# A change to a kernel

A Trainium2 kernel in raw Bass. Each change is traced through the code before it is run; then its result is given, and at the end why.

## The inputs

From the reference program:

~~~python
D_MODEL = 1024
BATCH = 1
SEQ = 512
DEPTH = 1
GRID_W = 64
CTX_LEN = 256
EPS = 1e-6
ROPE_BASE = 10000.0
Q_BLOCK = 128
N_MOD = 6
S5_WIDTH = D_MODEL // 4
S5_GROUP = 16
S5_GROUPS = S5_WIDTH // S5_GROUP
S5_STATE = 64
S5_DT_MIN = 0.001
S5_DT_MAX = 0.1
DIFF_HEADS = 4
DIFF_HEAD_DIM = 64
DIFF_V_DIM = 2 * DIFF_HEAD_DIM
DIFF_QK_WIDTH = DIFF_HEADS * 2 * DIFF_HEAD_DIM
DIFF_WIDTH = DIFF_HEADS * DIFF_V_DIM
DIFF_SCALE = DIFF_HEAD_DIM ** -0.5
MLA_HEADS = 4
MLA_Q_RANK = D_MODEL // 4
MLA_KV_RANK = D_MODEL // 8
MLA_NOPE = 64
MLA_ROPE = 32
MLA_V = 64
MLA_WIDTH = MLA_HEADS * MLA_V
MLA_SCALE = (MLA_NOPE + MLA_ROPE) ** -0.5
MIX_WIDTH = S5_WIDTH + DIFF_WIDTH + MLA_WIDTH
IN_SIZES = (S5_WIDTH, DIFF_QK_WIDTH, DIFF_QK_WIDTH, DIFF_WIDTH, MLA_Q_RANK, MLA_KV_RANK, MLA_ROPE)
IN_WIDTH = sum(IN_SIZES)
MOE_GROUPS = 4
MOE_PER_GROUP = 8
MOE_EXPERTS = MOE_GROUPS * MOE_PER_GROUP
MOE_TOP_K = 2
MOE_HIDDEN = D_MODEL // 2
kernel_name = "hybrid_s5_diffattn_mla_hmoe_dit"
~~~

The reference program's inputs, by name, type and shape:

~~~text
x: float32 [1, 512, 1024]
c: float32 [1, 1024]
ctx: float32 [1, 256, 1024]
c_ctx: float32 [1024]
w_mod: float32 [1, 1024, 6144]
b_mod: float32 [1, 6144]
norm_mix_g: float32 [1, 1024]
norm_ffn_g: float32 [1, 1024]
w_in: float32 [1, 1024, 2208]
s5_a_re: float32 [1, 2, 16, 64]
s5_a_im: float32 [1, 2, 16, 64]
s5_log_step: float32 [1, 2, 16]
s5_b_re: float32 [1, 2, 16, 64, 16]
s5_b_im: float32 [1, 2, 16, 64, 16]
s5_c_re: float32 [1, 2, 16, 16, 64]
s5_c_im: float32 [1, 2, 16, 16, 64]
s5_d: float32 [1, 256]
s5_w_glu: float32 [1, 256, 256]
s5_b_glu: float32 [1, 256]
diff_lambda: float32 [1, 4, 64]
diff_subln_g: float32 [1, 128]
mla_q_norm_g: float32 [1, 256]
mla_w_uq: float32 [1, 256, 384]
mla_kv_norm_g: float32 [1, 128]
mla_w_ukv: float32 [1, 128, 512]
w_out: float32 [1, 1024, 1024]
moe_w_group: float32 [1, 1024, 4]
moe_b_group: float32 [1, 4]
moe_w_router: float32 [1, 1024, 32]
moe_b_router: float32 [1, 32]
moe_w1: float32 [1, 32, 1024, 512]
moe_w3: float32 [1, 32, 1024, 512]
moe_w2: float32 [1, 32, 512, 1024]
final_norm_g: float32 [1024]
~~~

## The kernel

This version passes the check below. Parts that the changes do not touch are left out, as marked.

~~~python
import math
from contextlib import ExitStack
import concourse.bass as bass
from concourse import mybir
F32 = mybir.dt.float32
I32 = mybir.dt.int32
ALU = mybir.AluOpType
ACT = mybir.ActivationFunctionType
AX = mybir.AxisListType
P = 128
D = 1024
KD = D // P
# ... lines 13 to 28 left out
MH, MN, MR, MV = 4, 64, 32, 64
MQ = MN + MR
QRANK, KVRANK = 256, 128
# ... lines 32 to 52 left out
def build(nc, a, out):
    ctx = ExitStack()
    sems = {}
    def sem(name):
        if name not in sems:
            sems[name] = ctx.enter_context(nc.semaphore(name))
        return sems[name]
# ... lines 60 to 68 left out
    with ctx:
# ... lines 70 to 96 left out
        sml = sb("sml", [P, 512])
# ... lines 98 to 106 left out
        epsb = sb("epsb", [P, 1])
# ... lines 108 to 154 left out
        YT = S5R[:, 6400:7424].rearrange("p (h j c) -> p h j c", h=2, j=CH)
        YG = S5R[:, 7424:8448].rearrange("p (h j c) -> p h j c", h=2, j=CH)
        yt1 = S5R[:, 8448:9472].rearrange("p (h j c) -> p h j c", h=2, j=CH)
        LP = MP[:, 6928:7072].rearrange("p (r q k) -> p r q k", r=2, q=NPAIR)
        EM = MP[:, 7072:7144].rearrange("p (q k) -> p q k", q=NPAIR)
        BBar = ZR[:, 0:512].rearrange("p (r q m) -> p r q m", r=2, q=NPAIR)
        XN = QKV[:, 0:4096].rearrange("p (t d) -> p t d", t=NLT)
        lane1 = QKV[:, 6144:7168].rearrange("p (k t l) -> p k t l", k=TOPK, t=NLT)
        blk1 = QKV[:, 7168:7168 + 3 * NLT * NBLK].rearrange("p (t c b) -> p t c b", t=NLT, c=3)
        blk_of = [blk1[:, :, 0:2, :], S5Z[:, 11520:11520 + 2 * NLT * NBLK].rearrange("p (t c b) -> p t c b", t=NLT, c=2)]
        picked = lane1[:, 0].rearrange("p t l -> p (t l)")[:, 0:TOPK * NLT * NE].rearrange("p (k t e) -> p k t e", k=TOPK, t=NLT)
        GF = QKV[:, 4096:5120]
        fng = QKV[:, 5120:6144]
        ot1 = QKV[:, 6144:7168]
        hfT = HTR[:, 0:4096].rearrange("p (k t) -> p k t", k=KD)
        xhf = S5R[:, 0:4096].rearrange("p (t d) -> p t d", t=NLT)
        hg = MP[:, 6144:7168]
        hgT = QKV[:, 7168:8192].rearrange("p (k s) -> p k s", k=KD)
        ysb = QKV[:, 6144:7168]
        hid = GM[:, 0:512]
        hidT = GM[:, 512:1024].rearrange("p (k s) -> p k s", k=4)
        sg = wglu[:, :, :].rearrange("p k n -> p (k n)")
        rt = S5Z[:, 8192:11520]
        logit = rt[:, 0:144].rearrange("p (t e) -> p t e", t=NLT)
        rev = rt[:, 912:912 + NE]
        mask = rt[:, 144:272].rearrange("p (t e) -> p t e", t=NLT)
        oneh = rt[:, 272:528].rearrange("p (k t e) -> p k t e", k=TOPK, t=NLT)
        emsk = rt[:, 528:656].rearrange("p (t e) -> p t e", t=NLT)
        ra = rt[:, 656:784].rearrange("p (t e) -> p t e", t=NLT)
        rb = rt[:, 784:912].rearrange("p (t e) -> p t e", t=NLT)
        tri_inc, tri128 = rt[:, 1000:1032], rt[:, 1032:1064]
        fb_b, hb_b = rt[:, 1064:1192], rt[:, 1320:1448]
        fqh, endv, tots = rt[:, 2304:2307], rt[:, 2308:2311], rt[:, 2312:2315]
        nbt, left = rt[:, 1196:1200], rt[:, 1448:1449]
        cmpf, cmpq, cmph = rt[:, 1740:1740 + NBLK], rt[:, 2320:2320 + NBLK], rt[:, 1200:1200 + NBLK]
        triI128, rest128 = rt[:, 1504:1536], rt[:, 1536:1568]
        tdb, opp128, qb_b = rt[:, 2384:2512], rt[:, 2512:2544], rt[:, 2544:2672]
        cum = rt[:, 1640:1736].rearrange("p (t e) -> p t e", t=NLT - 1)
        virt, three, less1, kk, not_q, is_h, not_f, in_mix, in_q, quart, vw, vq = (
            rt[:, (1800 if i < 4 else 2424) + 64 * i:(1800 if i < 4 else 2424) + 64 * i + NBLK] for i in range(12))
        n3q, nq, n3f, end_q, n_fq, n_all, cq, cf = (rt[:, 2060 + i:2061 + i] for i in range(8))
        wexp, last2, lanes = rt[:, 1568:1569], rt[:, 1570:1571], rt[:, 3200:3328]
        goh = rt[:, 1260:1276].rearrange("p (t g) -> p t g", t=NLT)
        gra = rt[:, 1276:1292].rearrange("p (t g) -> p t g", t=NLT)
        gidxf = rt[:, 1292:1308].rearrange("p (t g) -> p t g", t=NLT)
        junk = S5R[:, 8960:9984]
        junk2 = HTR[:, 4096:5120]
        rp = MP[:, 5648:6672].rearrange("p (i n) -> p i n", i=4)
        jk = MP[:, 6672:6928]
        wts = sb("wts", [P, 8, NLT])
        fcp = sb("fcp", [P, 2, KD])
        yk_of = [buf[:, 2048 * i:2048 * i + 2048].rearrange("p (k d) -> p k d", k=TOPK) for buf in (MP, HTR) for i in range(2)]
        def dram(name, shape, dt=F32):
            return nc.dram_tensor(name, shape, dt).ap()
        u_d = dram("u_d", [2 * P, CH, NCH])
        k_d = dram("k_d", [P, 2, KW])
        y_d = dram("y_d", [2 * P, CH, NCL])
        xh_d = dram("xh_d", [LAT, D])
        pair_d = dram("pair_d", [TOPK * LAT + 1, D])
        perm_d = dram("perm_d", [2, D])
        plan, slot_of = stream_plan()
        NL = len(plan)
        at = {what: n for n, what in enumerate(plan)}
        KH = KD // 2
        wbuf = [x.rearrange("p (m n) -> p m n", m=3) for x in (BIG[:, 0:12288], BIG[:, 12288:24576], S5Z[:, 0:12288])]
        def w13(side):
            return wbuf[side][:, 0:2].rearrange("p m (k h) -> p m k h", k=KD)
        def w2s(side):
            return wbuf[side][:, 2].rearrange("p (k d) -> p k d", k=4)
        def wslot(n, width=512):
            return W[:, slot_of[n], 0:KD * width].rearrange("p (k n) -> p k n", k=KD)
        def mslot(n):
            return W[:, slot_of[n], :].rearrange("p (k n) -> p k n", k=2)
        def before_in_slot(n):
            same = [m for m in range(n) if slot_of[m] == slot_of[n]]
            return same[-1] if same else None
        U_ORDER = (0, 2, 1, 3)
        ztiles = [("u", h) for h in U_ORDER]
        ztiles += [("q", t) for t in range(NCT, NT)] + [("k", t) for t in range(NT)] + [("m", t) for t in range(NT)]
# ... lines 234 to 240 stand in the diff
        unit0 = {b: min(u for u, (bb, _) in enumerate(units) if bb == b) for b in range(len(blocks))}
        NHD = DH + MH
        first_u = lambda b: unit0[b]
        last_u = lambda b: unit0[b] + (1 if blocks[b][0] == "d" else 0)
        ND = 2 * DH * NLT
        def unit_row(u):
            at0 = 1024 * (u % 3) if u < ND else 1024 * (u % 2)
            return PS[:, at0:at0 + TOK]
        val_steps = {4 * hd + 4 + i: (hd, (2 * i, 2 * i + 1)) for hd in range(DH) for i in range(3)}
        sq_at = {4 * h + 7 + h // 3: h for h in range(DH)}
        RMS_AT, DIAG_AT = 21, 22
        root_at = {23 + h: h for h in range(DH)}
        wide_at = {1: (M_G, 0), 2: (M_G, 1)}
        def turned_n(b):
            return 2 * b + 2 if blocks[b][0] == "d" else b + 1 + DH * NLT
        b7_order = [("wide", M_G, 0), ("wide", M_G, 1)]
        b7_order += [what for h in range(DH) for what in (("o", h), ("ss", h))]
        b7_order += [("root", h) for h in range(DH)]
        b7_order += [("wide", F_G, 0), ("wide", F_G, 1)]
        b7_n = {what: n for n, what in enumerate(b7_order)}
        def used(n):
            what = plan[n]
            if what[0] == "out":
                return sem("op"), NLT * (what[1] + 1)
            if what[0] == "in":
                kind = "uqkvm"[[Z_Q - S5W, Z_Q, Z_K, Z_V, Z_M].index(what[1])]
                return sem("z"), max(i for w, i in zi.items() if w[0] == kind) + 1
            return sem("mod_used"), KD // 2 * what[1] + what[2] + 1
        block = ctx.enter_context(nc.Block())
        @block.sync
        def _(sp):
            sp.dma_start(rows[R_C:R_C + 8], a["c"][0].rearrange("(r e) -> r e", e=P)).then_inc(sem("c_in"), 16)
            sp.dma_start(rows[R_CC:R_CC + 8], a["c_ctx"].rearrange("(r e) -> r e", e=P)).then_inc(sem("c_in"), 16)
            def load_tokens(t):
                src = a["ctx"][0, t * P:(t + 1) * P, :] if t < NCT else a["x"][0, (t - NCT) * P:(t - NCT + 1) * P, :]
                sp.dma_start(xs[:, t, :], src).then_inc(sem(f"tile_in{t}"), 16)
            for n, what in enumerate(plan):
                if n == 2:
                    for t in range(NT):
                        load_tokens(t)
                if before_in_slot(n) is not None:
                    sp.wait_ge(*used(before_in_slot(n)))
                if what[0] == "mod":
                    _, g, r = what
                    src = a["w_mod"][0][2 * P * r:2 * P * (r + 1), 2048 * g:2048 * (g + 1)]
                    sp.dma_start(mslot(n), src.rearrange("(k p) n -> p k n", p=P)).then_inc(sem(f"ring_in{slot_of[n]}"), 16)
                    continue
                if what[0] == "in":
                    src = a["w_in"][0][:, what[1]:what[1] + what[2]]
                else:
                    src = a["w_out"][0][:, 512 * what[1]:512 * (what[1] + 1)]
                sp.dma_start(wslot(n, src.shape[1]), src.rearrange("(k p) n -> p k n", p=P)).then_inc(
                    sem(f"ring_in{slot_of[n]}"), 16)
            sp.wait_ge(sem("scores"), ND)
            for t in range(NLT):
                sp.dma_start(XN[:, t, :], a["x"][0, t * P:(t + 1) * P, :]).then_inc(sem("xr_in"), 16)
            sp.dma_start(GF, a["b_mod"][0][F_G * D:(F_G + 1) * D].partition_broadcast(P)).then_inc(sem("gf_in"), 16)
            sp.wait_ge(sem("b7"), b7_n[("o", DH - 1)] + 1)
            sp.dma_start(fng, a["final_norm_g"].partition_broadcast(P)).then_inc(sem("fng_in"), 16)
            def load13(e, side, m, piece):
                src = a["moe_w1" if m == 0 else "moe_w3"][0]
                src = src[e:e + 1] if isinstance(e, int) else src[bass.ds(e, 1)]
                src = src.rearrange("e (p k) n -> p (e k) n", k=KD)[:, KH * piece:KH * (piece + 1), :]
                sp.dma_start(w13(side)[:, m, KH * piece:KH * (piece + 1), :], src).then_inc(sem(f"w13_in{piece}{side}"), 16)
            def load2(e, side):
                src = a["moe_w2"][0]
                src = src[e:e + 1] if isinstance(e, int) else src[bass.ds(e, 1)]
                sp.dma_start(w2s(side).rearrange("p (m f) d -> p m (f d)", m=2),
                             src.rearrange("e (m p f) n -> p (e m) (f n)", m=2, f=2)).then_inc(sem(f"w2_in{side}"), 16)
            slot_free = [max(n for n in range(NL) if slot_of[n] == m) for m in range(RING)]
            sp.wait_ge(*used(slot_free[1]))
            load13(NE - 1, 0, 1, 0)
            load13(NE - 1, 0, 1, 1)
            sp.wait_ge(sem("o_l"), 2)
            sp.wait_ge(sem("b7_free"), len(b7_order))
            sp.wait_ge(sem("rms"), 1)
            load13(0, 2, 1, 0)
            load13(0, 2, 1, 1)
            sp.wait_ge(*used(slot_free[2]))
# ... lines 320 to 370 left out
        def _(pool):
# ... lines 372 to 374 left out
            st(pool.memset(epsb[:, :], EPS))
# ... lines 376 to 399 left out
            pool.memset(epsb[:, :], EPS).then_inc(sem("consts"), 1)
# ... lines 401 to 503 left out
        def _(pe):
# ... lines 505 to 567 left out
            def turn_tile(w):
                n = ti[w]
                pe.wait_ge(sem("qr"), n + 1)
                if n >= 2:
                    pe.wait_ge(sem("turned_out"), n if turns[n - 1] == ("kr", 0) else n - 1)
# ... lines 573 to 585 left out
            def turn_rope():
                n = ti[("kr", 0)]
                pe.wait_ge(sem("qr"), n + 1)
                pe.wait_ge(sem("turned_out"), n)
                for t in range(NT):
                    ins = tr(PS[0:MR, 2048 + t * P:2048 + (t + 1) * P], KR[:, t, :], ident)
                ins.then_inc(sem("turned"), 1)
# ... lines 593 to 662 left out
                    ins.then_inc(sem("bu"), 1)
            def s5_outputs(d):
                pe.wait_ge(sem("hh"), d + 1)
                k0, c0 = (1, NCC - 1) if d == 0 else (0, NCC + 1)
                if d == 1:
                    pe.wait_ge(sem("yacc"), 2)
                if d == 1:
                    pe.wait_ge(sem("t_in"), 16 * CH)
                    for q in range(NPAIR):
                        for g2 in range(2):
                            mm(bank(7 - g2, NCL, q * NCL), TPL[:, 2 * q + g2, :], UU[:, 2 * q + g2, NCC:NCH],
                               start=(q == 0), stop=False, skip_group_check=True)
                for r in range(2):
                    for q in range(NPAIR):
                        for g2 in range(2):
                            s = slice(NS * g2, NS * g2 + NS)
                            ins = mm(bank(7 - g2, NCL, q * NCL), CL[s, r, q, k0:k0 + CH, :].rearrange("p k n -> p (k n)"),
                                     HH[s, r, q, c0:c0 + NCL], start=(d == 0 and r == 0 and q == 0), stop=(r == 1),
                                     skip_group_check=True)
                            if r == 1 and q == NPAIR - 1:
                                ins.then_inc(sem("yy"), 1)
            def gated():
                pe.wait_ge(sem("yg"), 1)
                pe.wait_ge(sem("small_in"), 16 * 8)
                for mo in range(2):
                    dst = z_bank(("g", mo))
                    for k in range(2):
                        ins = mm(dst, wglu[:, k, mo * P:(mo + 1) * P], YG[:, k].rearrange("p j c -> p (j c)"),
                                 start=(k == 0), stop=(k == 1))
                    ins.then_inc(sem("z"), 1)
            project("q", 2)
            s5_kernel(0)
            project("q", 3)
            s5_turn(0)
            project("q", 4)
            s5_inputs(0, 0)
            turn_tile(("q", 2))
            turn_tile(("q", 3))
            s5_inputs(0, 1)
            project("q", 5)
            project("k", 0)
            project("k", 1)
            turn_tile(("q", 4))
            s5_outputs(0)
            turn_tile(("q", 5))
            turn_tile(("k", 0))
            project("k", 2)
            turn_tile(("k", 1))
            project("k", 3)
            turn_tile(("k", 2))
            project("k", 4)
            turn_tile(("k", 3))
            project("k", 5)
            project("m", 0)
            turn_tile(("k", 4))
            s5_kernel(1)
            project("m", 1)
            project("m", 2)
            turn_tile(("k", 5))
            s5_turn(1)
            turn_tile(("m", 0))
            s5_inputs(1, 0)
            turn_tile(("m", 1))
            s5_inputs(1, 1)
            project("m", 3)
            project("m", 4)
            project("m", 5)
            project("v", 0)
            turn_tile(("m", 2))
            s5_outputs(1)
            project("v", 1)
            turn_tile(("m", 3))
            pe.wait_ge(sem("yacc"), 4)
            mod_rows(1, 0, 6)
            project("v", 2)
            turn_tile(("m", 4))
            mod_rows(1, 1, 6)
            project("v", 3)
            turn_tile(("m", 5))
# ... lines 742 to 748 stand in the diff
            project("uq", 4)
            turn_tile(("uq", 3))
# ... lines 751 to 756 stand in the diff
            project("uq", 5)
            project_latent("kn", 0)
            project_latent("kn", 1)
            turn_tile(("uq", 5))
            mod_rows(2, 2, 7)
            project_latent("kn", 2)
            project_latent("kn", 3)
            project_latent("nv", 0)
            mod_rows(2, 3, 7)
            project_latent("nv", 1)
            project_latent("nv", 2)
            turn_mod(2, 7)
            pe.wait_ge(sem("turned_out"), len(turns))
            pe.wait_ge(sem("z_free"), len(ztiles))
            pe.wait_ge(sem("s5_mix"), 2)
            pe.wait_ge(sem("modc"), 3)
            def scores(u):
                b, m = units[u]
                kind, h, t = blocks[b]
                if u >= 3:
                    pe.wait_ge(sem("probs"), u - 2 if u < ND else u - 1)
                if kind == "d":
                    s, kt, qt = slice(DHD * m, DHD * m + DHD), KT, QT
                else:
                    s, kt, qt = slice(0, MQ), MKT, MQT
                row = unit_row(u)
                for k0, kn in ((0, 512), (512, TOK - 512)):
                    ins = mm(row[:, k0:k0 + kn], qt[s, h, t * P:(t + 1) * P], kt[s, h, k0:k0 + kn], start=True, stop=True)
                ins.then_inc(sem("scores"), 1)
            def turn_probs(b, dst, ks):
                for i, k in enumerate(ks):
                    kind, h, t = blocks[b]
                    src = pbuf[:, 2 * (b % 2) + (1 if kind == "d" else 0), :]
                    ins = tr(PS[:, dst + i * P:dst + (i + 1) * P], src[:, k * P:(k + 1) * P], ident)
                return ins
            def turn_first(b):
                pe.wait_ge(sem("pc"), b + 1)
                if b >= 1:
                    pe.wait_ge(sem("pt_out"), 2 * b)
                turn_probs(b, 512 * 6, range(4)).then_inc(sem("pt"), 1)
            def turn_rest(b):
                pe.wait_ge(sem("pt_out"), 2 * b + 1)
                turn_probs(b, 512 * 6, range(4, NT)).then_inc(sem("pt"), 1)
            def turn_whole(b):
                pe.wait_ge(sem("pc"), b + 1)
                pe.wait_ge(sem("pt_out"), turned_n(b - 1))
                turn_probs(b, 512 * 4, range(NT)).then_inc(sem("pt"), 1)
            def bank7(what):
                if b7_n[what] >= 1:
                    pe.wait_ge(sem("b7_free"), b7_n[what])
            def values(hd, ks):
                if ks[0] == 0:
                    pe.wait_ge(sem("pt_out"), turned_n(4 * hd + 3))
                    bank7(("o", hd))
                for k in ks:
                    ins = mm(bank(7), VV[:, k, hd * P:(hd + 1) * P], pT[:, hd % 2, k, :], start=(k == 0), stop=(k == NT - 1))
                if ks[-1] == NT - 1:
                    ins.then_inc(sem("b7"), 1)
            def pair_values(hd, c):
                for k in range(NT):
                    for j in range(2):
                        v0 = MV * (hd - DH - 1 + j)
                        ins = mm(PS[MV * j:MV * j + MV, 3072:3584][:, c], MVV[:, k, v0:v0 + MV], pT[:, j, k, c],
                                 start=(k == 0), stop=(k == NT - 1))
                return ins
            def squares(h):
                bank7(("ss", h))
                pe.wait_ge(sem("sq"), h + 1)
                for t in range(NLT):
                    ins = mm(bank(7, 1, t), sq[:, t * P:(t + 1) * P], ones[:, 0:1], start=True, stop=True)
                ins.then_inc(sem("b7"), 1)
            def roots(h):
                bank7(("root", h))
                pe.wait_ge(sem("diag"), h + 1)
                mm(bank(7), ones, sq, start=True, stop=True).then_inc(sem("b7"), 1)
            def wide(term, half):
                bank7(("wide", term, half))
                q = 32 * (2 * (term % 2) + half)
                mm(bank(7), ones[q:q + 1, :], modrow_of[term // 2][q:q + 1, :], start=True, stop=True).then_inc(sem("b7"), 1)
# ... lines 836 to 1037 left out
        def _(act):
# ... lines 1039 to 1057 left out
            def root_ms(src, n, dst, what, jnk):
                ajk(A(jnk, src, ACT.Square, accum_out=dst))
                ajk.settle()
                A(dst, dst, ACT.Sqrt, scale=1.0 / n, bias=epsb[:, 0:1]).then_inc(sem(what), 1)
# ... lines 1062 to 1067 left out
            act.wait_ge(sem("turns"), 1)
# ... lines 1069 to 1090 left out
                for r in range(2):
                    src = ang[r][:, 0:NPAIR * (NPOW + NCH)].rearrange("p (q m) -> p q m", q=NPAIR)
                    A(LP[:, r], src[:, :, 0:NPOW], ACT.Sin, scale=TWO_PI_DOWN)
                    A(ECS[:, r], src[:, :, NPOW:], ACT.Sin, scale=TWO_PI_DOWN)
                A(EM, EM, ACT.Exp).then_inc(sem("tabs"), 1)
            def turn_out(w):
                n = ti[w]
                act.wait_ge(sem("turned"), n + 1)
                kind, t = w
                b = 4 + n % 2
                src = bank(b).rearrange("p (h t) -> p h t", h=4)
                lt = slice((t - NCT) * P, (t - NCT + 1) * P)
                tok = slice(t * P, (t + 1) * P)
                if kind == "q":
                    ins = A(QT[:, :, lt], src, ACT.Copy, scale=DSCALE)
                elif kind == "k":
                    ins = A(KT[:, :, tok], src, ACT.Copy)
                elif kind == "uq":
                    ins = A(MQT[0:MQ, :, lt], src[0:MQ], ACT.Copy, scale=MSCALE)
                elif kind == "kr":
                    act.wait_ge(sem("y_out"), 16 * CH)
                    for h in range(MH):
                        ins = A(MKT[MN:MQ, h, :], PS[0:MR, 2048:2048 + TOK], ACT.Copy)
                else:
                    if t >= NCT:
                        for j in range(2):
                            A(CQT[:, j, lt], src[:, j], ACT.Copy, scale=cols[:, R_QN + j:R_QN + j + 1])
                    ins = A(CKVT[:, tok], src[:, 2], ACT.Copy, scale=cols[:, R_KVN:R_KVN + 1])
                ins.then_inc(sem("turned_out"), 1)
            def s5_evac_kernel(d):
                act.wait_ge(sem("kk"), d + 1)
                taps = bank(6, 2 * P).rearrange("p (c m) -> p c m", c=2)
                if d == 0:
                    A(ksb[:, :, 7 * GRP:], taps, ACT.Copy).then_inc(sem("ksb"), 1)
                else:
                    A(ksb[:, :, 0:7 * GRP], taps[:, :, 0:7 * GRP], ACT.Copy).then_inc(sem("ksb"), 1)
            def s5_evac_turned(d):
                for c in range(4):
                    act.wait_ge(sem("pb_t"), 4 * d + c + 1)
                    A(PBT[:, c // 2, 4 * (c % 2):4 * (c % 2) + 4].rearrange("p q s -> p (q s)"), bank(6 + c % 2), ACT.Copy).then_inc(
                        sem("pbt"), 1)
            def squares_of_m(t):
                act.wait_ge(sem("z"), zi[("m", t)] + 1)
                src = bank(zi[("m", t)] % 4)
                if t >= NCT:
                    ajk(A(jk[:, 0:QRANK], src[:, 0:QRANK], ACT.Square, accum_out=sml[:, 16 + t:17 + t]))
                    ajk.settle()
                ajk(A(jk[:, 0:KVRANK], src[:, QRANK:QRANK + KVRANK], ACT.Square, accum_out=sml[:, 24 + t:25 + t]))
                ajk.settle()
                if t >= NCT:
                    A(sml[:, 16 + t:17 + t], sml[:, 16 + t:17 + t], ACT.Sqrt, scale=1.0 / QRANK, bias=epsb[:, 0:1])
                A(sml[:, 24 + t:25 + t], sml[:, 24 + t:25 + t], ACT.Sqrt, scale=1.0 / KVRANK, bias=epsb[:, 0:1]).then_inc(
                    sem("m_ms"), 1)
            s5_tables(0)
            s5_evac_kernel(0)
            s5_evac_turned(0)
            turn_out(("q", 2))
            turn_out(("q", 3))
            turn_out(("q", 4))
            turn_out(("q", 5))
            turn_out(("k", 0))
            turn_out(("k", 1))
            s5_tables(1)
            turn_out(("k", 2))
            turn_out(("k", 3))
            turn_out(("k", 4))
            s5_evac_kernel(1)
            squares_of_m(0)
            squares_of_m(1)
            squares_of_m(2)
            turn_out(("k", 5))
            s5_evac_turned(1)
            act.wait_ge(sem("k_out"), 16)
            turn_out(("m", 0))
            turn_out(("m", 1))
            squares_of_m(3)
            squares_of_m(4)
            squares_of_m(5)
            turn_out(("m", 2))
# ... lines 1170 to 1176 stand in the diff
            turn_out(("uq", 2))
            turn_out(("uq", 3))
            for mo in range(2):
# ... lines 1180 to 1185 stand in the diff
            def probs(u):
                b, m = units[u]
                if m == 0 and b >= 2:
                    act.wait_ge(sem("pt"), turned_n(b - 2))
                act.wait_ge(sem("nmax"), u + 1)
                A(pbuf[:, 2 * (b % 2) + m, :], unit_row(u), ACT.Exp, bias=sml[:, 64 + u:65 + u],
                  accum_out=sml[:, 160 + u:161 + u]).then_inc(sem("probs"), 1)
            def probs_out(b, src0, ks, n):
                kind, h, t = blocks[b]
                hd = b // 4
                if hd >= 2 and t == 0:
                    if hd - 2 < DH:
                        act.wait_ge(sem("b7"), b7_n[("o", hd - 2)] + 1)
                    if hd >= DH + 2:
                        act.wait_ge(sem("o_l"), 1)
                act.wait_ge(sem("pt"), n)
                A(pT[:, hd % 2, ks.start:ks.stop, t * P:(t + 1) * P],
                  PS[:, src0:src0 + len(ks) * P].rearrange("p (k q) -> p k q", k=len(ks)), ACT.Copy).then_inc(sem("pt_out"), 1)
            def head_out(h):
                act.wait_ge(sem("b7"), b7_n[("o", h)] + 1)
                A(mix[:, 2 + h, :], bank(7), ACT.Copy).then_inc(sem("b7_free"), 1)
                if h >= 1:
                    act.wait_ge(sem("b7"), b7_n[("ss", h - 1)] + 1)
                act.wait_ge(sem("b7_free"), b7_n[("o", h)] + 1)
                A(sq, mix[:, 2 + h, :], ACT.Square).then_inc(sem("sq"), 1)
            def pair_out(i):
                act.wait_ge(sem("o_l"), i + 1)
                A(mix[:, 6 + i, :], bank(6), ACT.Copy).then_inc(sem("b6_free"), 1)
            heads_out = {4 * h + 6: h for h in range(DH)}
            NBD = DH * NLT
            probs(0)
            probs(1)
            for b in range(NBD):
                probs(first_u(b + 1))
                probs_out(b, 512 * 6, range(4), 2 * b + 1)
                if b + 1 < NBD:
                    probs(last_u(b + 1))
                probs_out(b, 512 * 6, range(4, NT), 2 * b + 2)
                if b in heads_out:
                    head_out(heads_out[b])
            for b in range(NBD, len(blocks)):
                if b + 1 < len(blocks):
                    probs(unit0[b + 1])
                probs_out(b, 512 * 4, range(NT), turned_n(b))
                if b in heads_out:
                    head_out(heads_out[b])
                if b == 4 * (DH + 2):
                    pair_out(0)
                if b == RMS_AT:
                    act.wait_ge(sem("ssq"), DH)
                    A(ssq, ssq, ACT.Sqrt, scale=1.0 / P).then_inc(sem("rms"), 1)
            pair_out(1)
            act.wait_ge(sem("gfc"), 1)
            for t in range(NLT):
                act.wait_ge(sem("xn"), NLT + t + 1)
                root_ms(XN[:, t, :], D, sml[:, 32 + t:33 + t], "xn_ms", junk2)
                if t >= 1:
                    for t2 in ([t - 1] if t < NLT - 1 else [t - 1, t]):
                        act.wait_ge(sem("xhf_tr"), t2 + 1)
                        for k in range(4):
                            ins = A(hfT[:, k, t2 * P:(t2 + 1) * P], bank(4 + 2 * (t2 % 2), P, k * P), ACT.Identity,
                                    scale=gfc[:, k:k + 1], bias=modc[:, 8 * F_SH + k, 0:1])
                        ins.then_inc(sem("hfT_a"), 1)
            act.wait_ge(sem("g_in"), 1)
            A(gra, gra, ACT.Exp).then_inc(sem("g_exp"), 1)
            act.wait_ge(sem("e_in"), 1)
            A(wts[:, 4, :], wts[:, 4, :], ACT.Exp).then_inc(sem("e_exp"), 1)
            act.wait_ge(sem("ends"), 1)
            for b in range(2):
                A(lanes.rearrange("p (h a c b) -> p b h a c", h=2, a=8, b=2)[:, b],
                  bank(4, P).rearrange("p (h b c a) -> p b h a c", h=2, b=2, a=8)[:, b], ACT.Copy).then_inc(sem("e_exp"), 1)
            act.wait_ge(sem("routed"), 1)
            act.wait_ge(sem("perm_in"), 16)
            mixed = act.value_load(btab[0:1, NBLK:NBLK + 1], min_val=0, max_val=NTRI) + 1
            small = act.value_load(btab[0:1, NBLK + 1:NBLK + 2], min_val=0, max_val=NTRI) + 2
            last = act.value_load(btab[0:1, NBLK + 2:NBLK + 3], min_val=0, max_val=NTRI) + 3
            def rows_T(b):
                act.wait_ge(sem("hg_tr"), b + 1)
                for k in range(4):
# ... lines 1265 to 1306 left out
        def _(dve):
# ... lines 1308 to 1346 left out
            cp(sml[:, 501:502], epsb[:, :]).then_inc(sem("turns"), 1)
# ... lines 1348 to 1396 left out
            cp(sml[:, 500:501], epsb[:, :]).then_inc(sem("gmc"), 1)
# ... lines 1398 to 1422 left out
            def s5_setup(d, between=lambda i: None):
# ... lines 1424 to 1435 left out
                cp(sml[:, 502:503], epsb[:, :]).then_inc(sem("ang"), 1)
# ... lines 1437 to 1499 left out
                cp(sml[:, 504:505], epsb[:, :]).then_inc(sem("cl"), 1)
                between(2)
                times_powers([PB[:, 0], PB[:, 1]], bb, k0, CH, False)
                cp(sml[:, 503:504], epsb[:, :]).then_inc(sem("pb"), 1)
# ... lines 1504 to 1508 left out
            def s5_scan(d):
# ... lines 1510 to 1547 left out
                cp(sml[:, 505:506], epsb[:, :]).then_inc(sem("hh"), 1)
# ... lines 1549 to 1558 left out
                even, odd = src.rearrange("p h (f two) -> p h f two", two=2)[:, :, :, 0], \
                    src.rearrange("p h (f two) -> p h f two", two=2)[:, :, :, 1]
                de, do = dst.rearrange("p h (f two) -> p h f two", two=2)[:, :, :, 0], \
                    dst.rearrange("p h (f two) -> p h f two", two=2)[:, :, :, 1]
                c, s = (bc(turn[:, i, t, f0:f0 + nf], nh, 1) for i in (1, 2))
                r = [rp[:, i, 0:nh * nf].rearrange("p (h f) -> p h f", h=nh) for i in range(4)]
                st(tt(r[0], even, c, ALU.mult))
                st(tt(r[1], odd, s, ALU.mult))
                st(tt(r[2], even, s, ALU.mult))
                st(tt(r[3], odd, c, ALU.mult))
                st.settle()
                st(tt(de, r[0], r[1], ALU.subtract))
                st(tt(do, r[2], r[3], ALU.add))
                st.settle()
            def evacuate(w):
                kind, t = w
                dve.wait_ge(sem("z"), zi[w] + 1)
                src = bank(zi[w] % 4)
                n = ti.get(w)
                if n is not None:
                    if n >= 2:
                        dve.wait_ge(sem("turned"), n - 1)
                    dst = QR[:, n % 2, :]
                lt = t - NCT
                if kind in ("q", "k"):
                    if t >= NCT:
                        rope(dst.rearrange("p (h f) -> p h f", h=2 * DH), src.rearrange("p (h f) -> p h f", h=2 * DH),
                             2 * DH, DHD // 2, lt, 0)
                    else:
                        st(cp(dst, src))
                elif kind == "v":
                    st(cp(VV[:, t, :], src))
                elif kind == "m":
                    dve.wait_ge(sem("m_ms"), t + 1)
                    if t >= NCT:
                        st(V.reciprocal(sml[:, 16 + t:17 + t], sml[:, 16 + t:17 + t]))
                    st(V.reciprocal(sml[:, 24 + t:25 + t], sml[:, 24 + t:25 + t]))
                    st.settle()
                    if t >= NCT:
                        st(ts(dst[:, 0:QRANK], src[:, 0:QRANK], sml[:, 16 + t:17 + t], None, ALU.mult))
                    st(ts(dst[:, QRANK:QRANK + KVRANK], src[:, QRANK:QRANK + KVRANK], sml[:, 24 + t:25 + t], None, ALU.mult))
                    kr = src[:, QRANK + KVRANK:QRANK + KVRANK + MR]
                    if t >= NCT:
                        rope(KR[:, t:t + 1, :], kr.unsqueeze(1), 1, MR // 2, lt, 32)
                    else:
                        st(cp(KR[:, t, :], kr))
                elif kind == "uq":
                    s3 = src[:, 0:MH * MQ].rearrange("p (h f) -> p h f", h=MH)
                    d3 = dst[:, 0:MH * MQ].rearrange("p (h f) -> p h f", h=MH)
                    st(cp(d3[:, :, 0:MN], s3[:, :, 0:MN]))
                    rope(d3[:, :, MN:], s3[:, :, MN:], MH, MR // 2, lt, 32)
                elif kind == "kn":
                    pr, half = divmod(t, 2)
                    t0, nt = (0, 512) if half == 0 else (512, TOK - 512)
                    for g in range(2):
                        st(cp(MKT[0:MN, 2 * pr + g, t0:t0 + nt], src[MN * g:MN * (g + 1), 0:nt]))
                else:
                    st(cp(MVV[:, 2 * t:2 * t + 2, :].rearrange("p t e -> p (t e)"), src))
                st.settle()
                if n is not None:
                    cp(sml[:, 506:507], epsb[:, :]).then_inc(sem("qr"), 1)
                cp(sml[:, 507:508], epsb[:, :]).then_inc(sem("z_free"), 1)
            s5_setup(0, lambda i: (evacuate_u(i), evacuate_u(3) if i == 2 else None))
            dve.wait_ge(sem("rope_t"), 2)
            evacuate(("q", 2))
            evacuate(("q", 3))
            s5_scan(0)
            evacuate(("q", 4))
            evacuate(("q", 5))
            evacuate(("k", 0))
            evacuate(("k", 1))
            s5_add(0)
            s5_setup(1, lambda i: evacuate(("k", i + 2)))
            evacuate(("k", 5))
            evacuate(("m", 0))
            evacuate(("m", 1))
            evacuate(("m", 2))
            s5_scan(1)
            evacuate(("m", 3))
# ... lines 1638 to 1644 stand in the diff
            dve.wait_ge(sem("y_in"), 32)
            for h in range(2):
                st(stt(YT[:, h], UT[:, h, :, NCC:], cols[:, R_SD + h:R_SD + h + 1], YT[:, h], ALU.mult, ALU.add))
            st.settle()
            st(tt(yt1, YT, YT, ALU.mult))
            st.settle()
            st(ts(yt1, yt1, 0.044715, 1.0, ALU.mult, ALU.add))
            st.settle()
            tt(yt1, yt1, YT, ALU.mult).then_inc(sem("gelu_in"), 1)
            evacuate(("v", 3))
            evacuate(("v", 4))
            dve.wait_ge(sem("tanh"), 1)
            st(ts(yt1, yt1, 0.5, 0.5, ALU.mult, ALU.add))
            st.settle()
# ... lines 1659 to 1664 stand in the diff
            for mo in range(2):
                dve.wait_ge(sem("s5_sig"), mo + 1)
                tt(mix[:, mo, :].rearrange("p (c j) -> p j c", j=CH), YG[:, mo], yt1[:, mo], ALU.mult).then_inc(
                    sem("s5_mix"), 1)
                cp(sml[:, 509 + mo:510 + mo], epsb[:, :]).then_inc(sem("z_free"), 1)
            evacuate(("v", 5))
            evacuate(("uq", 5))
            for i in range(4):
                evacuate(("kn", i))
            for i in range(3):
                evacuate(("nv", i))
            mod_cols(2, (8, 2), 7, "modc")
            dve.wait_ge(sem("modc"), 3)
            stt(gfc[:, :], modc[:, 8 * F_SC:8 * F_SC + 8, 0], 1.0, cols[:, R_GFFN:R_GFFN + 8], ALU.add,
                ALU.mult).then_inc(sem("gfc"), 1)
            def maxima(u):
                dve.wait_ge(sem("scores"), u + 1)
                V.tensor_reduce(sml[:, 64 + u:65 + u], unit_row(u), AX.X, ALU.max, negate=True).then_inc(sem("nmax"), 1)
            def combine(b):
                kind = blocks[b][0]
                u = unit0[b]
                p0, p1 = pbuf[:, 2 * (b % 2), :], pbuf[:, 2 * (b % 2) + 1, :]
                if kind == "l":
                    dve.wait_ge(sem("probs"), u + 1)
                    st(V.reciprocal(sml[:, 208 + u:209 + u], sml[:, 160 + u:161 + u]))
                    st.settle()
                    ts(p0, p0, sml[:, 208 + u:209 + u], None, ALU.mult).then_inc(sem("pc"), 1)
                    return
                dve.wait_ge(sem("probs"), u + 2)
                st(V.reciprocal(sml[:, 209 + u:210 + u], sml[:, 161 + u:162 + u]))
                st(tt(sml[:, 208 + u:209 + u], sml[:, 160 + u:161 + u], sml[:, 493:494], ALU.mult))
                st.settle()
                st(tt(sml[:, 209 + u:210 + u], sml[:, 209 + u:210 + u], sml[:, 208 + u:209 + u], ALU.mult))
                st.settle()
                stt(p1, p1, sml[:, 209 + u:210 + u], p0, ALU.mult, ALU.add).then_inc(sem("pc"), 1)
            def diagonal(h):
                dve.wait_ge(sem("b7"), b7_n[("root", h - 1) if h >= 1 else ("ss", DH - 1)] + 1)
                tt(sq.rearrange("p (t n) -> p t n", t=NLT), bc(ident, NLT, 1), bc(ssq[:, NLT * h:NLT * h + NLT], P, 2),
                   ALU.mult).then_inc(sem("diag"), 1)
            def sums_of_squares(h):
                sums = sml[:, 160 + 8 * h:160 + 8 * h + 8].rearrange("p (t m) -> p t m", m=2)[:, :, 0]
                sums2 = sml[:, 304 + 4 * h:308 + 4 * h]
                st(tt(sums2, sums, sums, ALU.mult))
                st.settle()
                st(ts(sums2, sums2, EPS * P, None, ALU.mult))
                st.settle()
                dve.wait_ge(sem("b7"), b7_n[("ss", h)] + 1)
                tt(ssq[:, NLT * h:NLT * h + NLT], bank(7, NLT), sums2, ALU.add).then_inc(sem("b7_free"), 1)
                dve.wait_ge(sem("b7_free"), b7_n[("ss", h)] + 1)
                cp(sml[:, 508:509], epsb[:, :]).then_inc(sem("ssq"), 1)
            def add_wide(term, half):
                dve.wait_ge(sem("b7"), b7_n[("wide", term, half)] + 1)
                dve.wait_ge(sem("gm_in" if term == M_G else "gf_in"), 16)
                g = (GM if term == M_G else GF)[:, 512 * half:512 * half + 512]
                tt(g, g, bank(7), ALU.add).then_inc(sem("b7_free"), 1)
            NBD = DH * NLT
            maxima(0)
            maxima(1)
            for b in range(len(blocks)):
                if b + 1 < len(blocks) and b + 1 != NBD:
                    maxima(first_u(b + 1))
                combine(b)
                if b + 1 == NBD:
                    maxima(first_u(b + 1))
                if b + 1 < len(blocks) and last_u(b + 1) > first_u(b + 1):
                    maxima(last_u(b + 1))
                if b in wide_at:
                    add_wide(*wide_at[b])
                if b in sq_at:
                    sums_of_squares(sq_at[b])
                if b == DIAG_AT:
                    dve.wait_ge(sem("rms"), 1)
                    st(V.reciprocal(ssq, ssq))
                    st.settle()
                    diagonal(0)
                if b in root_at:
                    h = root_at[b]
                    dve.wait_ge(sem("b7"), b7_n[("root", h)] + 1)
                    stt(mix[:, 2 + h, :], mix[:, 2 + h, :], sml[:, 494:495], bank(7), ALU.mult, ALU.mult).then_inc(
# ... lines 1744 to 1919 left out
            for k in range(TOPK):
# ... lines 1921 to 1928 left out
                cp(sml[:, 508 + k:509 + k], epsb[:, :]).then_inc(sem("spread"), 1)
# ... lines 1930 to 2058 left out
~~~

## The check

Each version is built for the chip and then run in the instruction-level simulator with its race detector on. The run must end, and the outputs must be finite and agree with the reference within bounds. A version can fail by a data race, a semaphore race, a deadlock, NaN or inf, wrong values, a read of memory that it has not written, or a refusal by the build. The simulator fills memory that was never written with NaN and refuses most reads of bytes that still belong to an earlier tile. The race detector takes semaphore waits and drains, with what follows from them, as order. Queue order serves between TensorE's matmuls and transposes, except in the row-tile case below; on another engine it does not order a compute instruction's write after an earlier compute instruction's read, whatever the distance. It also counts as data races, when nothing orders them, two engines on one PSUM bank and 32-partition quadrant, reads included; two matmuls from different row tiles of one tiling mode into one bank and quadrant; and two Pool instructions in which different Q7 cores both read or both write the same 16 partitions, the cores being counted from each operand's start partition. A wait on an engine's compute instruction covers its earlier compute instructions. Most reads of SBUF or PSUM bytes last written under another tensor's name are refused, padding included.

## Change 1, to the kernel above

~~~diff
--- before.py
+++ after.py
@@ -234,7 +234,7 @@
         ztiles += [("v", t) for t in range(5)] + [("uq", 2), ("uq", 3), ("uq", 4), ("g", 0), ("g", 1), ("v", 5), ("uq", 5)]
         ztiles += [("kn", i) for i in range(4)] + [("nv", i) for i in range(3)]
         zi = {w: n for n, w in enumerate(ztiles)}
-        turns = [w for w in ztiles if w[0] in ("q", "k", "m")] + [("kr", 0)] + [w for w in ztiles if w[0] == "uq"]
+        turns = [w for w in ztiles if w[0] in ("q", "k", "m")] + [("uq", 2), ("uq", 3), ("kr", 0), ("uq", 4), ("uq", 5)]
         ti = {w: n for n, w in enumerate(turns)}
         blocks = [("d", h, t) for h in range(DH) for t in range(NLT)] + [("l", h, t) for h in range(MH) for t in range(NLT)]
         units = [(b, m) for b, w in enumerate(blocks) for m in range(2 if w[0] == "d" else 1)]
@@ -742,7 +742,6 @@
             mod_rows(1, 2, 6)
             project("v", 4)
             mod_rows(1, 3, 6)
-            turn_rope()
             project("uq", 2)
             project("uq", 3)
             turn_tile(("uq", 2))
@@ -751,6 +750,7 @@
             mod_rows(2, 0, 7)
             turn_mod(1, 6)
             gated()
+            turn_rope()
             project("v", 5)
             mod_rows(2, 1, 7)
             turn_tile(("uq", 4))
@@ -1170,7 +1170,6 @@
             turn_out(("m", 3))
             turn_out(("m", 4))
             turn_out(("m", 5))
-            turn_out(("kr", 0))
             act.wait_ge(sem("gelu_in"), 1)
             A(yt1, yt1, ACT.Tanh, scale=math.sqrt(2.0 / math.pi)).then_inc(sem("tanh"), 1)
             mod_copy(1, 6)
@@ -1180,6 +1179,7 @@
                 act.wait_ge(sem("z"), zi[("g", mo)] + 1)
                 A(yt1[:, mo].rearrange("p j c -> p (j c)"), bank(zi[("g", mo)] % 4), ACT.Sigmoid,
                   bias=cols[:, R_BGLU + mo:R_BGLU + mo + 1]).then_inc(sem("s5_sig"), 1)
+            turn_out(("kr", 0))
             turn_out(("uq", 4))
             turn_out(("uq", 5))
             mod_copy(2, 7)
@@ -1638,7 +1638,6 @@
             s5_add(1)
             evacuate(("m", 4))
             evacuate(("m", 5))
-            cp(sml[:, 511:512], epsb[:, :]).then_inc(sem("qr"), 1)
             evacuate(("v", 0))
             evacuate(("v", 1))
             evacuate(("v", 2))
@@ -1659,6 +1658,7 @@
             tt(YG, yt1, YT, ALU.mult).then_inc(sem("yg"), 1)
             evacuate(("uq", 2))
             evacuate(("uq", 3))
+            cp(sml[:, 511:512], epsb[:, :]).then_inc(sem("qr"), 1)
             evacuate(("uq", 4))
             mod_cols(1, (6, 2), 6, "modc")
             dve.wait_ge(sem("yg"), 1)
~~~

### Trace

1. The hunks, in order.
 - `turns`: index order becomes q2..q5 (0-3), k0..k5 (4-9), m0..m5 (10-15), uq2 16, uq3 17, kr 18, uq4 19, uq5 20. Before, kr was 16, uq2 17 and uq3 18. This touches QR slots `n % 2`, banks `4 + n % 2`, and the values of `qr`, `turned` and `turned_out`.
 - PE: `turn_rope()` is removed from before `project("uq", 2)`.
 - PE: it is placed after `gated()`, before `project("v", 5)`.
 - ACT: `turn_out(("kr", 0))` is removed after m5.
 - ACT: it is placed after the two sigmoids, before uq4.
 - DVE: the bare `qr` increment through `sml[:, 511:512]` is removed after m5.
 - DVE: it is placed between uq3 and uq4.

2. Does each queue count in `turns` order? DVE posts `qr` for uq2 (17), uq3 (18), the bare copy (19), uq4 (20), uq5 (21). PE turns m5 (16), uq2 (17), uq3 (18), kr (19), uq4, uq5. ACT takes out m5, uq2, uq3, kr, uq4, uq5. All three match the list.

3. QR slots on DVE, with `dve.wait_ge(sem("turned"), n - 1)`. uq2 is slot 0 and waits 15; its last reader, m4 (14), has counted. uq3 is slot 1 and waits 16, covering m5. uq4 is n=19, slot 1, waits 18, and its prior owner uq3 (17) is covered. uq5 is slot 0, waits 19, and uq2 (16) is long done. Kr uses KR, not QR, so skipping slot 0 at 18 is harmless.

4. PSUM. `turn_rope` writes `PS[0:MR, 2048 ...]` through 2815, which is bank 4 and half of bank 5. It waits `turned_out` 18, so uq2 (bank 4) and uq3 (bank 5) have been read. uq4 goes to bank 5: `turns[18] == ("kr", 0)`, so it waits 19 and kr has been read. uq5 goes to bank 4 and waits 19, which also includes kr. uq2 in bank 4 waits 15 (m4 read), uq3 in bank 5 waits 16 (m5 read). The special case in `turn_tile` moves with the list.

5. Is KR complete when PE reads it? It waits `qr` 19, and only the bare copy yields 19, since uq4's increment is later on DVE. The m evacuations that write KR end in `st.settle()` and lie well before. A wait on the copy covers them.

6. The removed PE wait was `turned_out` 16 ahead of `project("uq", 2)`. Could the projection now read CQT too early? The body of `project` is left out, so the printed waits are used. `turn_tile(("m", 4))` waits 13, so m2 is out; `turn_tile(("m", 5))` waits 14, so m3 is out. Both precede uq2 and uq3, which need m2 and m3. `turn_tile(("uq", 2))` waits 15 before `project("uq", 4)`, and `turn_tile(("uq", 3))` waits 16 before uq5 and the latent projections, which need all CKVT tiles. Even without a wait inside `project`, the data is ordered.

7. The removed ACT wait is `y_out` at `16 * CH`. Next on ACT stands `act.wait_ge(sem("gelu_in"), 1)`, posted by DVE after `y_in` 32. The issuer of those loads is left out; a reload of `y_d` has to follow its stores. The write of MKT itself still carries its own `y_out` wait, now only later. DVE's kn copies write partitions 0-63 of MKT, kr writes 64-95: disjoint.

8. Can the new positions form a cycle? PE reaches `gated()` needing `yg`, which DVE posts before uq2. After it, `turn_rope` needs `qr` 19 (DVE past uq3) and `turned_out` 18 (ACT past uq3). DVE's uq3 needs its projection and `turned` 16. ACT's uq3 needs `mod_copy(1, 6)`, whose rows PE issued earlier, and `turned` 18, also issued earlier. ACT then needs both g tiles, issued on PE before `turn_rope`. Then kr needs `turned` 19, with nothing between.

9. DVE after the copy: uq4 needs its projection and `turned` 18, both before `turn_rope`; `mod_cols(1, ...)` follows `turn_mod(1, 6)`, also earlier on PE. `project("v", 5)` reuses uq3's z bank, whose `z_free` DVE posts before the bare copy. `turn_tile(("uq", 4))` needs `turned_out` 19, which ACT posts after the sigmoids without needing uq4. No cycle shows.

10. Consumers: PE waits `turned_out` at `len(turns)`, still 21, before scores, so kr is in MKT. The bare copy posts no `z_free`, so that count is unaltered.

11. Weighing: no fault was met. The riskiest new access is `turn_rope` writing banks 4 and 5 between uq3 and uq4; `pe.wait_ge(sem("turned_out"), n)` with n=18, and the 19 for uq4, close it. What remains is hidden use of `ti[("kr", 0)]` or of `turns` positions. The forecast is a pass.

Verdict before the run: it passes the check (chance of passing: 91 in 100).

### Result

The version passed the check. It also gave the right result on a Trainium2 chip.

## Why change 1 passed

A near version deadlocked:

~~~text
DeadlockException: Deadlock detected!
simulate(): machine quiescent with 17 timeline(s) still parked — deadlock:
  core 0 I-1387: parked on SemWait { wait: SyncWait { sync_type: semaphore, id: 189, ant_name: Some("qr"), wait_mode: sem_ge_imm, wait_value: Some(19), wait_reg: None }, receive_overhead_ns: 12 }
  core 0 I-3191: parked on SemWait { wait: SyncWait { sync_type: semaphore, id: 190, ant_name: Some("turned"), wait_mode: sem_ge_imm, wait_value: Some(19), wait_reg: None }, receive_overhead_ns: 8 }
[cut]
~~~

From that version to this one:

~~~diff
--- before.py
+++ after.py
@@ -235,5 +235,5 @@
         ztiles += [("kn", i) for i in range(4)] + [("nv", i) for i in range(3)]
         zi = {w: n for n, w in enumerate(ztiles)}
-        turns = [w for w in ztiles if w[0] in ("q", "k", "m")] + [("uq", t) for t in range(4)] + [("kr", 0), ("uq", 4), ("uq", 5)]
+        turns = [w for w in ztiles if w[0] in ("q", "k", "m")] + [("uq", 2), ("uq", 3), ("kr", 0), ("uq", 4), ("uq", 5)]
         ti = {w: n for n, w in enumerate(turns)}
         blocks = [("d", h, t) for h in range(DH) for t in range(NLT)] + [("l", h, t) for h in range(MH) for t in range(NLT)]
~~~

`turns` fixes each tile's number and hence every value waited for, while the queues only count up. The move holds because the list's order equals the issue order. After m5 (number 15), DVE posts `qr` 17, 18, 19 for uq2, uq3 and the bare copy; PE turns uq2, uq3, kr; ACT copies out in the same order. Kr is number 18: `turn_rope` waits `turned_out` 18, so banks 4 and 5 have been read, and `turns[n - 1] == ("kr", 0)` makes uq4 wait 19.

The near version wrote `[("uq", t) for t in range(4)]`. It numbers two tiles that no queue turns, ("uq", 0) and ("uq", 1), so uq2 became 18. `turn_tile(("uq", 2))` then waits `qr` 19 and `turn_out(("uq", 2))` waits `turned` 19: the values in the two waits shown. Likely those are I-1387 and I-3191; the message does not name the instructions. DVE closes the circle in `evacuate(("uq", 2))`, waiting `turned` 17 when only 16 turns exist; its entry is not in the printed part. `qr` stops at 16.

The deciding rule is the code's: every entry of `turns` must be produced once, in that order, on all three queues. The message confirms it.

The trace in hindsight. Step 2 decided it by matching the three queues against `turns`; steps 3 and 4 recounted the QR slots and banks, and step 8 ruled out a cycle. Recounted: uq4 at 19 waits `turned` 18 and `turned_out` 19, `len(turns)` is 21, and v5 (z tile 30) shares bank 2 with uq3 (26). 

Step 6 worked without the body of `project`, and step 7 left the issuer of the `y_in` loads open. The pass shows no race and no hang there in the simulator, and the chip run gave the right result.

To carry over. When a list supplies the numbers for semaphore waits and one entry is moved, check that every entry has exactly one producer and one consumer on each queue, in list order, and recompute the wait values for the moved entry, for the entries it was moved past and for the entries after it.
